# A change to a kernel

A Trainium2 kernel in Tile. Each change is traced through the code before it is run; then its result is given, and at the end why.

## The inputs

From the reference program:

~~~python
D_MODEL = 1024
BATCH = 1
SEQ = 512
DEPTH = 2
HEAD_DIM = 64
ROPE_THETA = 10000.0
RMS_EPS = 1e-6
NEG_INF = -1e30
FORCE_SCORE = 1e9
BAND_BLK = 128
DIL_GROUPS = ((128, 1), (512, 4), (2048, 16))
A_GROUPS = len(DIL_GROUPS)
A_HEADS = 4
A_WIDTH = A_GROUPS * A_HEADS * HEAD_DIM
A_OUT = A_HEADS * HEAD_DIM
NSA_HEADS = 8
NSA_KV = 2
NSA_REP = NSA_HEADS // NSA_KV
NSA_Q_WIDTH = NSA_HEADS * HEAD_DIM
NSA_KV_WIDTH = NSA_KV * HEAD_DIM
NSA_BRANCHES = 3
CMP_LEN = 32
CMP_STRIDE = 16
CMP_HID = 256
SEL_LEN = 64
SEL_TOPK = 16
SEL_QBLK = 64
WIN_LEN = 512
D_FF = 2816
CONV_W = 3
N_MOD = 6
IN_SIZES = (A_WIDTH, A_WIDTH, A_WIDTH, NSA_Q_WIDTH,
            NSA_KV_WIDTH, NSA_KV_WIDTH, NSA_KV_WIDTH, NSA_KV_WIDTH, NSA_KV_WIDTH, NSA_KV_WIDTH,
            NSA_HEADS * NSA_BRANCHES, D_MODEL, D_MODEL)
N_IN = sum(IN_SIZES)
kernel_name = 'hybrid_dilated_nsa_convffn_adaln_block'
_drawn_inputs = setup_inputs
def setup_inputs(seed: int = 0) -> dict:
    key = jax.random.key(seed)
    ks = jax.random.split(key, 24)
    f32 = jnp.float32
    D = D_MODEL
    def nrm(k, shape, std):
        return jax.random.normal(k, shape, f32) * std
    return {
        'x': nrm(ks[0], (BATCH, SEQ, D), 1.0),
        'c': nrm(ks[1], (BATCH, D), 1.0),
        'norm1_g': 1.0 + nrm(ks[2], (DEPTH, D), 0.02),
        'norm2_g': 1.0 + nrm(ks[3], (DEPTH, D), 0.02),
        'final_g': 1.0 + nrm(ks[4], (D,), 0.02),
        'w_mod': nrm(ks[5], (DEPTH, D, N_MOD * D), 0.5 * D ** -0.5),
        'b_mod': nrm(ks[6], (DEPTH, N_MOD * D), 0.01),
        'w_in': nrm(ks[7], (DEPTH, D, N_IN), D ** -0.5),
        'cmp_pe_k': nrm(ks[8], (DEPTH, CMP_LEN, HEAD_DIM), 0.1),
        'cmp_pe_v': nrm(ks[9], (DEPTH, CMP_LEN, HEAD_DIM), 0.1),
        'cmp_w1_k': nrm(ks[10], (DEPTH, CMP_LEN * HEAD_DIM, CMP_HID), (CMP_LEN * HEAD_DIM) ** -0.5),
        'cmp_w2_k': nrm(ks[11], (DEPTH, CMP_HID, HEAD_DIM), CMP_HID ** -0.5),
        'cmp_w1_v': nrm(ks[12], (DEPTH, CMP_LEN * HEAD_DIM, CMP_HID), (CMP_LEN * HEAD_DIM) ** -0.5),
        'cmp_w2_v': nrm(ks[13], (DEPTH, CMP_HID, HEAD_DIM), CMP_HID ** -0.5),
        'w_br_a': nrm(ks[14], (DEPTH, A_OUT, D), A_OUT ** -0.5),
        'w_br_b': nrm(ks[15], (DEPTH, NSA_Q_WIDTH, D), NSA_Q_WIDTH ** -0.5),
        'w_out': nrm(ks[16], (DEPTH, D, D), D ** -0.5),
        'w_up': nrm(ks[17], (DEPTH, D, 2 * D_FF), D ** -0.5),
        'conv_w': nrm(ks[18], (DEPTH, CONV_W, 2 * D_FF), 0.5),
        'conv_b': nrm(ks[19], (DEPTH, 2 * D_FF), 0.01),
        'w_down': nrm(ks[20], (DEPTH, D_FF, D), D_FF ** -0.5),
    }
def setup_inputs(seed=0):
    import zlib
    import numpy as np
    out = dict(_drawn_inputs(seed))
    spreads = {}
    factors = {'norm1_g': 8.0,
     'norm2_g': 8.0,
     'final_g': 2.875,
     'b_mod': 6.003,
     'cmp_pe_k': 8.0,
     'cmp_pe_v': 7.875,
     'cmp_w1_k': 4.229,
     'cmp_w2_k': 4.299,
     'conv_b': 8.0}
    for name, (base, spread) in spreads.items():
        noise = np.random.default_rng([zlib.crc32(name.encode()), seed]).standard_normal(out[name].shape)
        drawn = base * np.exp(spread * noise) if base else spread * noise
        out[name] = jnp.asarray(drawn.astype(out[name].dtype))
    for name, factor in factors.items():
        out[name] = (out[name] * factor).astype(out[name].dtype)
    return out
~~~

## The kernel

This version passes the check below. Parts that the changes do not touch are left out, as marked.

~~~python
from contextlib import ExitStack, contextmanager
from itertools import chain
import numpy as np
import concourse.bass as bass
import concourse.tile as tile
from concourse import mybir
from concourse._compat import with_exitstack
F32 = mybir.dt.float32
F32R = mybir.dt.float32r
AF = mybir.ActivationFunctionType
ALU = mybir.AluOpType
AX = mybir.AxisListType
P = 128
S = 512
D = 1024
NB = S // P
KD = D // P
DEPTH = 2
HD = 64
DFF = 2816
NF = DFF // P
NU = 2 * NF
NCMP = 31
NEG = -1e30
EPS = 1e-6
LATER = 0
FIRST_PE = 2
MV = (True, True)
FREE = 7
FILL2, FILL3 = .4, 6
LEFT = 4
NSA_W = 48 + 40 * FILL2 + 12 * FILL3
PREP1 = 3
WARM = 256
C_TRI = 0
C_G0 = C_TRI + 512
C_G2 = C_G0 + 256
C_CM = C_G2 + P
C_VAL = C_CM + 4 * 32
C_COSN = C_VAL + 4
C_SINN = C_COSN + 256
C_COSP = C_SINN + 256
C_SINP = C_COSP + 256
C_END = C_SINP + 256
def shape_constants():
# ... lines 46 to 48 left out
    tri = np.where(k <= q, 0.0, NEG)
    t[:, C_TRI + 384:C_TRI + 512] = tri
    t[:, C_G0:C_G0 + P] = np.where(k >= q, 0.0, NEG)
    t[:, C_G0 + P:C_G0 + 2 * P] = tri
    t[:, C_G2:C_G2 + P] = np.where((k <= q) & ((q - k) % 4 == 0), 0.0, NEG)
    n = np.arange(32)
# ... lines 55 to 67 left out
    idn = np.concatenate([np.eye(P), np.ones((P, P))], 1).astype(np.float32)
    return {"consts": t, "idn": idn}
def part(gen, n, context):
    for i in range(n):
        with context():
            next(gen, None)
        if i % 2:
            yield
def together(*gens):
    gens = list(gens)
    while gens:
        for g in list(gens):
            if next(g, gens) is gens:
                gens.remove(g)
class Trunk:
    KEEP = dict(st=3, wh=2, wl=2, h=16, tmp=3)
    SLOTS = {
        "Y": dict(o=8, dq=14, cst=1),
        "AT": dict(a=14, v=4, p=8, pt=4, dk=6, mac=1, mss=2, z32=1, sig=1, sall=2, sw=2, sz=1, stN=1, stP=1,
                   s16=4, hid=1, hidT=1, w2=1, vc=1, den=8, nm=8),
        "ME": dict(yy=20, m=16, gate=2, xn=4),
        "FF": dict(act=44, gate=2, wr=16),
        "ST": dict(macc=8, ms=20, ws=16),
    }
    WIDE = ("wr", "ms", "macc", "ws")
    def __init__(self, ctx, tc, io, dbg=None):
        self.tc, self.nc, self.io, self.dbg = tc, tc.nc, io, dbg or {}
        self.tags = {}
        self.n = 0
        self.keep = ctx.enter_context(tc.tile_pool(name="keep", bufs=1, side="right"))
        self.ps = None
        self.psum(4)
        ctx.callback(lambda: self.ps.close())
        self.dr = ctx.enter_context(tc.tile_pool(name="dr", bufs=1, space=bass.MemoryType.DRAM))
    @contextmanager
    def scope(self, name):
        with self.tc.tile_pool(name=name, bufs=1, side="left", reuse_waits="tile") as pool:
            old = dict(self.tags)
            for tag, n in self.SLOTS[name].items():
                self.tags[tag] = (pool, n // 2 if tag in self.WIDE else n)
            yield
            self.tags = old
    def t(self, tag, shape, dt=F32, bufs=None):
        self.n += 1
        pool, n = self.tags.get(tag, (self.keep, bufs or self.KEEP.get(tag)))
        return pool.tile(shape, dt, tag=tag, name=f"{tag}_{self.n}", bufs=n)
    def psum(self, n):
        if self.ps:
            self.ps.close()
        self.n += 1
        self.ps = ExitStack()
        self.psp = self.ps.enter_context(self.tc.tile_pool(name=f"ps{self.n}", bufs=1, space=bass.MemoryType.PSUM, reuse_waits="tile"))
        self.PBUFS = dict(mm=n, at=8 - n)
    def pt(self, tag, shape=None):
        self.n += 1
        return self.psp.tile(shape or [P, 512], F32, tag=tag, name=f"p{tag}_{self.n}", bufs=self.PBUFS[tag])
    def dump(self, name, ap):
        if name in self.dbg:
            self.nc.sync.dma_start(self.dbg[name], ap)
    def load_x(self, b, half):
        self.x[b, half] = self.t("h", [P, 512])
        self.nc.sync.dma_start(self.x[b, half], self.xd[b * P:(b + 1) * P, half * 512:half * 512 + 512])
# ... lines 130 to 193 left out
    def load_consts(self):
        self.cst = self.t("cst", [P, C_END])
        self.nc.sync.dma_start(self.cst, self.io["consts"])
    @contextmanager
    def later(self, on=True):
        if on:
            with self.tc.high_priority(offset=-LATER):
                yield
        else:
            yield
    def mod_sum(self, l, g, c0, n, tags, out, vector=True):
        nc, io = self.nc, self.io
        acc = self.t(tags[0], [P, n])
# ... lines 207 to 222 left out
    def mod_cols(self, acc, p):
        for j in range(p.shape[-1]):
            self.nc.tensor.matmul(p[:, j:j + 1], acc[:, j * P:(j + 1) * P], self.ones[:, 0:1], start=True, stop=True)
    def mod_part(self, l, g, c0, n, tags, vector=True):
        acc = []
        yield from self.mod_sum(l, g, c0, n, tags, acc, vector)
        p = self.pt("at")[:, 0:n // P]
        self.mod_cols(acc[0], p)
        return p, self.bmc(l, g, c0 // P, n // P)
    def first_mod(self, AB):
        nc, io = self.nc, self.io
        def sums(c0, n, out):
            tags = ("macc", "ms")
            for _ in zip(self.mod_sum(0, 1, c0, n, tags, out), self.mod_sum(0, 0, c0, n, tags, out, False)):
                yield
# ... lines 238 to 259 left out
        for i, (c0, n) in enumerate(chunks):
# ... lines 261 to 270 left out
            A, B = AB[0][:, k:k + m], AB[1][:, k:k + m]
# ... lines 272 to 279 left out
    def warm(self):
        p = self.pt("at")
        for b in range(NB):
            for half in range(2):
                self.nc.tensor.matmul(p[:, 0:WARM], self.ident, self.x[b, half][:, 0:WARM], start=True, stop=True)
    def mod_scale(self, l, which, A, c0, n, tags, vector=True):
        nc = self.nc
        A = A[:, c0 // P:(c0 + n) // P]
        p, b = yield from self.mod_part(l, 3 * which + 1, c0, n, tags, vector)
        nc.vector.tensor_tensor(A, p, b, op=ALU.add)
        nc.vector.scalar_tensor_tensor(A, A, 1.0, self.ngc(l, which, c0 // P, n // P), op0=ALU.add, op1=ALU.mult)
    def mod_shift(self, l, which, B, c0, n, tags, vector=True):
        p, b = yield from self.mod_part(l, 3 * which, c0, n, tags, vector)
        self.nc.vector.tensor_tensor(B[:, c0 // P:(c0 + n) // P], p, b, op=ALU.add)
    def mod_affine(self, l, which, AB, c0, n, tags, vector=True):
        yield from self.mod_scale(l, which, AB[0], c0, n, tags, vector)
        yield from self.mod_shift(l, which, AB[1], c0, n, tags, vector)
    def new_AB(self):
        return self.t("modA", [P, KD], bufs=3), self.t("modB", [P, KD], bufs=3)
    def gate_row(self):
        self.n += 1
        return self.dr.tile([D], F32, tag="gd", name=f"gd{self.n}", bufs=2)
    def mod_gate(self, l, which, row, n, tags, vector=True):
        nc = self.nc
        gc = self.t("gcol", [P, KD], bufs=2)
        for c0 in range(0, D, n):
            p, b = yield from self.mod_part(l, 3 * which + 2, c0, n, tags, vector)
            nc.vector.tensor_tensor(gc[:, c0 // P:(c0 + n) // P], p, b, op=ALU.add)
        nc.sync.dma_start(row.rearrange("(k p) -> p k", p=P), gc)
    def row_bc(self, row, tag="gate"):
        out = []
        for half in range(2):
            g = self.t(tag, [P, 512])
            self.nc.sync.dma_start(g, row[half * 512:half * 512 + 512].partition_broadcast(P))
            out.append(g)
        return out
    def rstd(self, b, scratch):
        nc = self.nc
        ss = self.t("ss", [P, 2], bufs=4)
        for half in range(2):
            nc.scalar.activation(scratch[half], self.x[b, half], AF.Square, accum_out=ss[:, half:half + 1])
        nc.vector.tensor_tensor(ss[:, 0:1], ss[:, 0:1], ss[:, 1:2], op=ALU.add)
        nc.vector.tensor_scalar(ss[:, 0:1], ss[:, 0:1], 1.0 / D, EPS, op0=ALU.mult, op1=ALU.add)
        r = self.t("rs", [P, 1], bufs=4)
        nc.gpsimd.tensor_tensor(r, ss[:, 0:1], self.nhalf, op=ALU.pow)
        return r
    def norm_rows(self, blocks, tag):
        out = []
        for b in blocks:
            xn = [self.t(tag, [P, 512]) for _ in range(2)]
            r = self.rstd(b, xn)
            for half in range(2):
                self.nc.vector.tensor_scalar(xn[half], self.x[b, half], r, None, op0=ALU.mult)
            out.append(xn)
        return out
    def norm_chunk(self, xn, k, b0, AB, HL):
# ... lines 336 to 342 left out
        A, B = AB[0][:, k:k + 1], AB[1][:, k:k + 1]
# ... lines 344 to 347 left out
    def new_H(self):
        H = ([], [])
        for k in range(KD):
            for x in H:
                x.append(self.t("h", [P, S], F32R))
        return H
    def norm(self, AB, tag):
        xn = self.norm_rows((0, 1), tag)
        H = self.new_H()
        for k in range(6):
            self.norm_chunk(xn, k, 0, AB, H)
        xm = self.norm_rows((2, 3), tag)
        for k in (6, 7):
            self.norm_chunk(xn, k, 0, AB, H)
        for k in range(KD):
            self.norm_chunk(xm, k, 2, AB, H)
        return H
    @contextmanager
    def in_order(self):
        traced = self.nc.cur_bb.bb.instructions
        start = len(traced)
        yield
        for ins in self.nc.cur_bb.bb.instructions[start:]:
            if ins.engine == mybir.EngineType.PE:
                if self.last is not None:
                    self.tc.add_manual_dep(ins, self.last.name, mybir.DependencyInfo(
                        mybir.DependencyClass.NoSync, mybir.DependencyReason.DATA), reason="in order")
                self.last = ins
    def split(self, st, shape, tags=("wh", "wl")):
        hi = self.t(tags[0], shape, F32R)
        lo = self.t(tags[1], shape, F32R)
        self.nc.scalar.activation(hi, st, AF.Copy)
        self.nc.vector.tensor_sub(lo, st, hi.bitcast(F32))
        return hi, lo
    def w_tok(self, src, k0, nk, segs, N, tags=("wh", "wl")):
        st = self.t("st", [P, nk, N])
        off = 0
        for c0, c1 in segs:
            self.nc.sync.dma_start(st[:, :, off:off + c1 - c0],
                                   src[k0 * P:(k0 + nk) * P, c0:c1].rearrange("(k p) c -> p k c", p=P))
            off += c1 - c0
        return self.split(st, [P, nk, N], tags)
    def mm3(self, out, sh, sl, mh, ml, first, last):
        nc = self.nc
        nc.tensor.matmul(out, sh, mh, start=first, stop=False)
        nc.tensor.matmul(out, sh, ml, start=False, stop=False)
        nc.tensor.matmul(out, sl, mh, start=False, stop=last)
    def proj_steps(self, src, segs, H, evac, perm=False, tags="mm", resident=0, rtag=None, order=((0, 1), (2, 3)),
                   wtags=("wh", "wl"), ahead=False):
        N = sum(b - a for a, b in segs)
# ... lines 398 to 403 left out
        def mm(b, k, w, e):
            s = slice(b, S, 4) if perm else slice(b * P, (b + 1) * P)
            self.mm3(ps[b][:, :N], H[0][k][:, s], H[1][k][:, s], w[0][:, e, :], w[1][:, e, :], k == 0, k == nk - 1)
# ... lines 407 to 427 left out
    def proj_tok(self, *args, **kw):
        for _ in self.proj_steps(*args, **kw):
            pass
    def proj_feat(self, src, c0, H, out):
        wh, wl = self.w_tok(src, 0, KD, [(c0, c0 + P)], P)
        for k in range(KD):
            self.mm3f(out, wh[:, k], wl[:, k], H[0][k], H[1][k], k == 0, k == KD - 1)
    def proj_feat_halves(self, src, cols, H, tags, nk=KD):
        ws = []
        for c0 in cols:
            parts = [self.w_tok(src, k0, nk, [(c0, c0 + P)], P, tags) for k0 in range(0, KD, nk)]
            ws.append([[w[e][:, k] for w in parts for k in range(nk)] for e in range(2)])
        ps = [self.pt("mm") for _ in cols]
        for half in range(2):
            s = slice(half * 256, half * 256 + 256)
            for (wh, wl), p in zip(ws, ps):
                for k in range(KD):
                    self.mm3f(p[:, s], wh[k], wl[k], H[0][k][:, s], H[1][k][:, s], k == 0, k == KD - 1)
        return ps
    def mm3f(self, out, wh, wl, hh, hl, first, last):
        nc = self.nc
        nc.tensor.matmul(out, wh, hh, start=first, stop=False)
        nc.tensor.matmul(out, wh, hl, start=False, stop=False)
        nc.tensor.matmul(out, wl, hh, start=False, stop=last)
    def rope_terms(self, a, m, src, cosc, sinc, b, nh):
        nc = self.nc
        co = self.cst[:, cosc + b * HD:cosc + (b + 1) * HD]
        si = self.cst[:, sinc + b * HD:sinc + (b + 1) * HD]
        s4 = src.rearrange("p (h u f) -> p h u f", u=2, f=32)
        si4 = si.rearrange("p (u f) -> p u f", u=2)[:, None, :, :].to_broadcast([P, nh, 2, 32])
        nc.vector.tensor_tensor(m.rearrange("p (h u f) -> p h u f", u=2, f=32), s4[:, :, ::-1, :], si4, op=ALU.mult)
        co3 = co[:, None, :].to_broadcast([P, nh, HD])
        nc.vector.tensor_tensor(a.rearrange("p (h f) -> p h f", f=HD), src.rearrange("p (h f) -> p h f", f=HD), co3, op=ALU.mult)
    def qs_pair(self, blocks, tag):
        nc = self.nc
        p = self.pt("at")
        for b in range(NB):
            nc.tensor.transpose(p[:, b * P:(b + 1) * P], blocks[b], self.ident)
        out = []
        for h in range(2):
            o = self.t(tag, [P, S], F32R)
            a, z = slice(h * 64, h * 64 + 64), slice(64 - h * 64, 128 - h * 64)
            nc.scalar.activation(o[a, :], p[a, :], AF.Copy)
            nc.vector.tensor_sub(o[z, :], p[a, :], o[a, :].bitcast(F32))
            out.append(o)
        return out
    def k_dup(self, blocks, tag):
        nc = self.nc
        p = self.pt("at")
        for b in range(NB):
            nc.tensor.transpose(p[:, b * P:(b + 1) * P], blocks[b].rearrange("p u d -> p (u d)"), self.ident)
        kh = self.t(tag, [P, S], F32R)
        kl = self.t(tag, [P, S], F32R)
        nc.scalar.activation(kh, p, AF.Copy)
        nc.vector.tensor_sub(kl, p, kh.bitcast(F32))
        return kh, kl
    def softmax_rows(self, ps, mask, pout, negm, den):
        nc = self.nc
        nc.vector.tensor_tensor_reduce(out=pout, in0=ps, in1=mask, scale=-0.125, scalar=3e38, op0=ALU.add, op1=ALU.min,
                                       accum_out=negm)
        nc.scalar.activation(pout, pout, AF.Exp, bias=negm, scale=-1.0, accum_out=den)
    def hilo(self, src, hi, lo, scale=1.0):
        nc = self.nc
        nc.scalar.activation(hi, src, AF.Copy, scale=scale)
        if scale == 1.0:
            nc.vector.tensor_sub(lo, src, hi.bitcast(F32))
        else:
            nc.vector.scalar_tensor_tensor(lo, src, scale, hi.bitcast(F32), op0=ALU.mult, op1=ALU.subtract)
    def dil_proj(self, l, H, g, **kw):
        nc, W = self.nc, self.io["w_in"][l]
        qk = [self.t("dq", [P, 512]) for b in range(NB)]
        kd = [self.t("dq", [P, 4, 2, HD]) for b in range(NB if g == 0 else 0)]
        def ev(b, p):
            nc.scalar.activation(qk[b], p, AF.Copy)
            tmp = self.t("tmp", [P, 512])
            self.rope_terms(qk[b], tmp, qk[b], C_COSP if g else C_COSN, C_SINP if g else C_SINN, b, 8)
            if g:
                nc.vector.tensor_add(qk[b], qk[b], tmp)
                return
            x, m = (z[:, 256:].rearrange("p (h f) -> p h f", f=HD)[:, :, None, :].to_broadcast([P, 4, 2, HD]) for z in (qk[b], tmp))
            nc.gpsimd.tensor_tensor(kd[b], x, m, op=ALU.add)
            nc.vector.tensor_add(qk[b][:, 0:256], qk[b][:, 0:256], tmp[:, 0:256])
        return qk, kd, self.proj_steps(W, [(256 * g, 256 * g + 256), (768 + 256 * g, 1024 + 256 * g)], H, ev, perm=g > 0, **kw)
    def dil_heads(self, g, qk, kd, V, out):
        nc, cst = self.nc, self.cst
        st = self.stN if g == 0 else self.stP[:, :, g - 1, :]
        qs, pps, pos = {}, {}, {}
        def probs(h):
            if h % 2 == 0:
                qs[h], qs[h + 1] = self.qs_pair([qk[b][:, h * HD:(h + 2) * HD] for b in range(NB)], "dk")
            kh, kl = self.k_dup([kd[b][:, h] for b in range(NB)], "dk")
            q = qs.pop(h)
            pps[h] = []
            for bb in range(2):
                p = self.pt("at", [P, 2, 256])
                pp = self.t("p", [P, 2, 256])
                for e in range(2):
                    b = 2 * bb + e
                    c0 = P if b == 0 else 0
                    ks = slice((b - 1) * P + c0, (b + 1) * P)
                    nc.tensor.matmul(p[:, e, c0:], q[:, b * P:(b + 1) * P], kh[:, ks], start=True, stop=False)
                    nc.tensor.matmul(p[:, e, c0:], q[:, b * P:(b + 1) * P], kl[:, ks], start=False, stop=True)
                for e in range(2):
                    b = 2 * bb + e
                    c0 = P if b == 0 else 0
                    self.softmax_rows(p[:, e, c0:], cst[:, C_G0 + c0:C_G0 + 256], pp[:, e, c0:],
                                      st[:, b, h:h + 1], st[:, b, 4 + h:5 + h])
                pps[h].append(pp)
        def probs_pair(h, bb):
            if bb == 0:
                c = slice(h * HD, (h + 2) * HD)
                pq, pk = self.pt("at"), self.pt("at")
                for b in range(NB):
                    nc.tensor.transpose(pk[:, b * P:(b + 1) * P], qk[b][:, 256 + h * HD:256 + (h + 2) * HD], self.ident)
                for b in range(NB):
                    nc.tensor.transpose(pq[:, b * P:(b + 1) * P], qk[b][:, h * HD:(h + 2) * HD], self.ident)
                for u in range(2):
                    r = slice(u * HD, (u + 1) * HD)
                    for x, (kh, kl) in enumerate(self.kz):
                        self.hilo(pk[r, x * 256:x * 256 + 256].rearrange("p (b t) -> p b t", b=2), kh[r, :, u], kl[r, :, u])
                qs[h] = self.t("dk", [P, S], F32R), self.t("dk", [P, S], F32R)
                self.hilo(pq, *qs[h])
                pps[h] = []
            (kh, kl), (qh, ql) = self.kz[bb], qs[h]
            mask = cst[:, C_TRI + 384:C_TRI + 512] if g == 1 else cst[:, C_G2:C_G2 + P]
            p = self.pt("at", [P, 2, 2, P])
            pp = self.t("p", [P, 2, 2, P])
            for e in range(2):
                b = 2 * bb + e
                self.mm3(p[:, e], qh[:, b * P:(b + 1) * P], ql[:, b * P:(b + 1) * P], kh[:, e], kl[:, e], True, True)
            for e in range(2):
                for u in range(2):
                    self.softmax_rows(p[:, e, u], mask, pp[:, e, u], st[:, 2 * bb + e, h + u:h + u + 1], st[:, 2 * bb + e, 4 + h + u:5 + h + u])
            pps[h].append(pp)
        def values(h):
            u = h % 2
            if u == 0:
                pos[h // 2] = self.pt("at", [P, NB, 2, HD])
            po = pos[h // 2]
            vs = lambda b: V[b][:, h * HD:(h + 1) * HD]
            if g == 0:
                for bb in range(2):
                    pp = pps[h][bb]
                    pd = self.pt("at", [P, 2, 2, P])
                    td = self.t("pt", [P, 2, 2, P])
                    for e in range(2):
                        for c in range(2):
                            if bb + e + c:
                                nc.tensor.transpose(pd[:, e, c], pp[:, e, c * P:(c + 1) * P], self.ident)
                    if bb == 0:
                        nc.scalar.activation(td[:, 0, 1], pd[:, 0, 1], AF.Copy)
                        nc.scalar.activation(td[:, 1], pd[:, 1], AF.Copy)
                    else:
                        nc.scalar.activation(td, pd, AF.Copy)
                    for e in range(2):
                        b = 2 * bb + e
                        if b:
                            nc.tensor.matmul(po[:, b, u], td[:, e, 0], vs(b - 1), start=True, stop=False)
                        nc.tensor.matmul(po[:, b, u], td[:, e, 1], vs(b), start=b == 0, stop=True)
            else:
                pd = self.pt("at", [P, NB, P])
                td = self.t("pt", [P, NB, P])
                for b in range(NB):
                    nc.tensor.transpose(pd[:, b], pps[h - u][b // 2][:, b % 2, u], self.ident)
                nc.scalar.activation(td, pd, AF.Copy)
                for b in range(NB):
# ... lines 594 to 609 left out
    def values0(self, l, H):
        nc = self.nc
        V0 = [v[:, e] for v in (self.t("v", [P, 2, 256]) for _ in range(2)) for e in range(2)]
        sig = self.t("sig", [P, NB, 24], bufs=1)
        def ev(b, p):
            nc.scalar.activation(sig[:, b, :], p[:, 256:280], AF.Tanh, scale=0.5)
            nc.scalar.activation(V0[b], p[:, 0:256], AF.Copy)
        yield V0
        yield from self.proj_steps(self.io["w_in"][l], [(1536, 1792), (3584, 3608)], H, ev, ahead=True)
        nc.vector.tensor_scalar(sig, sig, 1.0, 0.5, op0=ALU.add, op1=ALU.mult)
        self.sg = sig.rearrange("p b (h r) -> p b h r", r=3)
    def values12(self, l, H):
        V12 = [self.t("v", [P, 512]) for b in range(NB)]
        yield [v[:, 0:256] for v in V12], [v[:, 256:512] for v in V12]
        yield from self.proj_steps(self.io["w_in"][l], [(1792, 2304)], H,
                                   lambda b, p: self.nc.scalar.activation(V12[b], p, AF.Copy), perm=True)
    def dil_combine(self, l, O):
        nc = self.nc
        sd = self.dr.tile([S, 24], F32, tag="sd", name=f"sd{l}", bufs=1)
# ... lines 629 to 663 left out
    def cmp_proj(self, l, H, tags):
        return self.proj_feat_halves(self.io["w_in"][l], (2816, 2944), H, tags)
    def cmp_steps(self, l, H, ps, wtags):
        w = [self.w_tok(self.io["w_in"][l], 0, 2, [(2816, 3072)], 256, wtags)]
        yield
        for k0 in range(0, KD, 2):
            wh, wl = w.pop()
            if k0 + 2 < KD:
                w.append(self.w_tok(self.io["w_in"][l], k0 + 2, 2, [(2816, 3072)], 256, wtags))
            for k in (k0, k0 + 1):
                for m, p in enumerate(ps):
                    c = slice(m * P, (m + 1) * P)
                    self.mm3f(p, wh[:, k - k0, c], wl[:, k - k0, c], H[0][k], H[1][k], k == 0, k == KD - 1)
            yield
# ... lines 678 to 694 left out
    def compress(self, l, T2, KC):
        nc, io = self.nc, self.io
        for which in "kv":
            hl = []
            for t2 in T2[which]:
                for c in range(2):
                    x = t2[:, 4 * c:4 * c + 4].rearrange("p a g n -> p a (g n)")
                    w = self.t("a", [P, 4, P], F32R)
                    self.hilo(x, w[:, :, 0:64], w[:, :, 64:P])
                    hl.append(w)
            ph = self.pt("at")[:, 0:256]
            for j in range(8):
                w1 = self.w_tok(io["cmp_w1_" + which][l], 2 * j, 2, [(0, 256)], 256, ("a", "a"))
                for a in range(2):
                    x = 2 * j + a
                    for e in range(2):
                        nc.tensor.matmul(ph, hl[x // 4][:, x % 4], w1[e][:, a], start=x + e == 0, stop=x + e == 16)
                if j % 4 == 3:
                    yield
            hid = self.t("hid", [64, 256], bufs=1)
            low = self.t("tmp", [64, 256])
            nc.scalar.activation(low, ph[64:P], AF.Copy)
            nc.vector.tensor_tensor(low, ph[0:64], low, op=ALU.add)
            nc.scalar.activation(hid, low, AF.Tanh, scale=0.5)
            nc.vector.scalar_tensor_tensor(hid, hid, 1.0, low, op0=ALU.add, op1=ALU.mult)
            pt = self.pt("at")
            for c in range(2):
                nc.tensor.transpose(pt[:, c * 64:c * 64 + 64], hid[:, c * P:(c + 1) * P], self.ident[0:64, 0:64])
            hT = self.t("hidT", [P, 2, 64], bufs=1)
            nc.vector.tensor_scalar(hT, pt[:, 0:128].rearrange("p (c n) -> p c n", c=2), 0.5, None, op0=ALU.mult)
            w2 = self.t("w2", [P, 2, 2, HD], bufs=1)
            for c in range(2):
                nc.sync.dma_start(w2[:, :, c, :], io["cmp_w2_" + which][l].rearrange("(k p) c -> p k c", p=P))
            po = self.pt("at")
            if which == "k":
                for c in range(2):
                    nc.tensor.matmul(po[:, 0:64], w2[:, c].rearrange("p u d -> p (u d)"), hT[:, c], start=c == 0, stop=c == 1)
                KC["k"] = self.t("z32", [P, 2, 32], bufs=1)
                nc.vector.tensor_copy(KC["k"], po[:, 0:64].rearrange("p (g n) -> p g n", g=2))
            else:
                for g in range(2):
                    for c in range(2):
                        nc.tensor.matmul(po[0:32, g * HD:(g + 1) * HD], hT[:, c, g * 32:(g + 1) * 32], w2[:, c, 0], start=c == 0, stop=c == 1)
                vc = self.t("vc", [32, 2, P], F32R, bufs=1)
                self.hilo(po[0:32, 0:128].rearrange("p (g d) -> p g d", g=2), vc[:, :, 0:HD], vc[:, :, HD:P])
                KC["v"] = vc
            yield
    def nsa_keys(self, l, H, V, kd):
        nc = self.nc
        for b in range(NB):
# ... lines 745 to 748 left out
        def ev(b, p):
            kk = self.t("tmp", [P, 256])
            v = p.rearrange("p (r s c) -> p r s c", r=2, s=2)
            nc.scalar.activation(kk.rearrange("p (r c) -> p r c", r=2), v[:, :, 0, :], AF.Copy)
            vv = v[:, :, 1, :].rearrange("p r (g d) -> p r g d", g=2)
            nc.scalar.activation(V[b][:, :, :, 0:HD], vv, AF.Copy)
            nc.vector.tensor_sub(V[b][:, :, :, HD:P], vv, V[b][:, :, :, 0:HD].bitcast(F32))
            tmp = self.t("tmp", [P, 512])[:, 0:256]
            self.rope_terms(kk, tmp, kk, C_COSN, C_SINN, b, 4)
            for g in range(2):
                x, m = (z.rearrange("p (r g d) -> p r g d", r=2, g=2)[:, :, g, None, :].to_broadcast([P, 2, 2, HD]) for z in (kk, tmp))
                nc.vector.tensor_tensor(kd[g, b // 2][:, b % 2], x, m, op=ALU.add)
        yield from self.proj_steps(self.io["w_in"][l], [(3072, 3584)], H, ev)
    def nsa_queries(self, l, H, KC, qr, PC):
        nc, cst, sg = self.nc, self.cst, self.sg
# ... lines 764 to 767 left out
        def ev(b, p):
            nc.scalar.activation(qn[b], p, AF.Copy)
            t, m = self.t("tmp", [P, 512]), self.t("tmp", [P, 512])
            self.rope_terms(t, m, qn[b], C_COSN, C_SINN, b, 8)
            for g in range(2):
                c = slice(g * 256, g * 256 + 256)
                nc.vector.tensor_tensor(qr[g, b // 2][:, b % 2], t[:, c], m[:, c], op=ALU.add)
        KZ = []
        for g in range(2):
            z = self.t("p", [P, 4, 4, 32])
            nc.gpsimd.memset(z, 0.0)
            for h in range(4):
                nc.gpsimd.tensor_copy(z[:, h, h], KC["k"][:, g])
            kz = [self.t("p", [P, 4, P], F32R) for _ in range(2)]
            self.hilo(z.rearrange("p a h n -> p a (h n)"), *kz)
            KZ.append(kz)
        yield from self.proj_steps(self.io["w_in"][l], [(2304, 2816)], H, ev)
        yield True
        for g in range(2):
            ps = self.pt("at")
            for hp in range(2):
                qs = self.qs_pair([qn[b][:, (2 * g + hp) * P:(2 * g + hp + 1) * P] for b in range(NB)], "dk")
                for u in range(2):
                    h = 2 * hp + u
                    for e in range(2):
                        nc.tensor.matmul(ps, KZ[g][e][:, h], qs[u], start=h + e == 0, stop=h + e == 4)
            st = self.t("tmp", [P, S])
            nc.scalar.activation(st, ps, AF.Copy)
            p = self.pt("at", [P, NB, 4, 32])
            for b in range(NB):
                nc.tensor.transpose(p[:, b].rearrange("p h n -> p (h n)"), st[:, b * P:(b + 1) * P], self.ident)
            pc = self.t("a", [P, NB, 4, 32])
            cm = cst[:, C_CM:C_CM + 128].rearrange("p (b n) -> p b n", b=4)[:, :, None, :].to_broadcast([P, NB, 4, 32])
            nc.vector.tensor_tensor(pc, p, cm, op=ALU.add)
            mx = self.t("s16", [P, NB, 4])
            nc.vector.tensor_reduce(mx, pc, op=ALU.max, axis=AX.X)
            nc.vector.tensor_tensor(pc, pc, mx[:, :, :, None].to_broadcast([P, NB, 4, 32]), op=ALU.subtract)
            nc.scalar.activation(pc, pc, AF.Exp, scale=0.125)
            den = self.t("s16", [P, NB, 4])
            nc.vector.tensor_reduce(den, pc, op=ALU.add, axis=AX.X)
            nc.vector.reciprocal(den, den)
            nc.vector.tensor_tensor(den, den, sg[:, :, 4 * g:4 * g + 4, 0], op=ALU.mult)
            nc.vector.tensor_tensor(den, den, cst[:, C_VAL:C_VAL + 4, None].to_broadcast([P, NB, 4]), op=ALU.mult)
            nc.vector.tensor_tensor(pc, pc, den[:, :, :, None].to_broadcast([P, NB, 4, 32]), op=ALU.mult)
            PC.append(pc)
            yield
    def nsa(self, KC, V, kd, qr, PC, y, gates):
        nc, cst, sg = self.nc, self.cst, self.sg
        KT, QS, OP = {}, {}, {}
        kt_tag, qs_tags = ("a", "dk"), (("a", "a"), ("dk", "mss"))
        def prep(g):
            for c in range(2):
                y.append(self.t("o", [P, S]))
            QS[g] = []
            for e in range(2):
                with self.in_order():
                    KT[g, e] = self.k_dup([kd[g, b // 2][:, b % 2, e] for b in range(NB)], kt_tag[g])
                yield
                with self.in_order():
                    QS[g] += self.qs_pair([qr[g, b // 2][:, b % 2, e * P:(e + 1) * P] for b in range(NB)], qs_tags[g][e])
                yield
        def scores(g, i, rs, out):
            n, m = P * (i + 1), max(4 // (i + 1) & ~1, 1)
            tri = cst[:, C_TRI + 512 - n:C_TRI + 512]
            den = self.t("den", [P, len(rs), 4])
            pps = []
            for e, r in enumerate(rs):
                kh, kl = KT[g, r]
                for h0 in range(0, 4, m):
                    p = self.pt("at", [P, m, n])
                    with self.in_order():
                        for u in range(m):
                            q = QS[g][h0 + u][:, i * P:(i + 1) * P]
                            nc.tensor.matmul(p[:, u], q, kh[:, :n], start=True, stop=False)
                            nc.tensor.matmul(p[:, u], q, kl[:, :n], start=False, stop=True)
                    pp = self.t("p", [P, m, n])
                    for u in range(m):
                        self.softmax_rows(p[:, u], tri, pp[:, u], self.t("nm", [P, 1]), den[:, e, h0 + u:h0 + u + 1])
                        out[r, h0 + u] = pp[:, u]
                    pps.append((e, h0, pp))
                    if len(pps) < len(rs) * 4 // m:
                        yield m * n
            w = self.t("den", [P, len(rs), 4])
            nc.vector.reciprocal(w, den)
            nc.vector.tensor_tensor(w, w, sg[:, i, 4 * g:4 * g + 4, 1 + rs[0]:2 + rs[-1]].rearrange("p h r -> p r h"), op=ALU.mult)
            for e, h0, pp in pps:
                if m == 4:
                    nc.vector.tensor_tensor(pp, pp, w[:, e, :, None].to_broadcast([P, 4, n]), op=ALU.mult)
                else:
                    for u in range(m):
                        nc.vector.tensor_scalar(pp[:, u], pp[:, u], w[:, e, h0 + u:h0 + u + 1], None, op0=ALU.mult)
            yield m * n
        def transposes(src, rows):
            p = self.pt("at")
            with self.in_order():
                for h in range(4):
                    nc.tensor.transpose(p[rows, h * P:(h + 1) * P], src(h), self.ident)
            th, tl = self.t("pt", [P, 512], F32R), self.t("pt", [P, 512], F32R)
            self.hilo(p[rows], th[rows], tl[rows])
            return th[rows], tl[rows]
        def values(g, i, rs, Ps):
            jobs = [(lambda h, r=r, j=j: Ps[r, h][:, j * P:(j + 1) * P], V[j][:, r, g, :], slice(0, P))
# ... lines 870 to 877 left out
                def products(tt, v=v, first=first, last=last):
                    with self.in_order():
                        for e in range(2):
                            nc.tensor.matmul(o, v, tt[e], start=first and e == 0, stop=last and e == 1)
                    if last:
                        finish(g, i, o)
                yield lambda src=src, rows=rows: transposes(src, rows), products
        def finish(g, i, o):
            ol = self.t("tmp", [P, 512])
            nc.scalar.activation(ol[0:64, :], o[64:128, :], AF.Copy)
            o4 = o.rearrange("p (c u q) -> p c u q", c=2, u=2)
            l4 = ol.rearrange("p (c u q) -> p c u q", c=2, u=2)
            for c in range(2):
                for u in range(2):
                    nc.vector.tensor_tensor(y[2 * g + c][u * 64:u * 64 + 64, i * P:(i + 1) * P], o4[0:64, c, u, :],
                                            l4[0:64, c, u, :], op=ALU.add)
        def fill(weight):
            weights.append(weight)
            self.due += weight * unit_fill
            with self.in_order():
                while self.due >= 1 and next(gates, gates) is not gates:
                    self.due -= 1
# ... lines 900 to 907 left out
        held = None
# ... lines 909 to 928 left out
    def gates(self, l, H, G):
        W = self.io["w_in"][l]
# ... lines 931 to 942 left out
    def merge(self, l, G, yA, yB):
        nc, io = self.nc, self.io
        M = ([], [])
        Y = []
# ... lines 947 to 974 left out
    def residual(self, src, Hs, row, rtag, spill=True):
        nc = self.nc
        new = self.dr.tile([S, D], F32, tag="xd", name=f"xd_{self.n}", bufs=2) if spill else None
# ... lines 978 to 983 left out
            def ev(b, p):
                if not gate:
                    gate.extend(self.row_bc(row))
                t = self.t("tmp", [P, 512])
                nc.vector.tensor_tensor(t, p, gate[half], op=ALU.mult)
                x = self.x[b, half]
                nc.vector.tensor_add(x, x, t)
                if spill:
                    nc.sync.dma_start(new[b * P:(b + 1) * P, cs], x)
# ... lines 993 to 996 left out
    def ffn_early(self, l, H):
        cols = (0, NF, 1, NF + 1)
        return dict(zip(cols, self.proj_feat_halves(self.io["w_up"][l], [c * P for c in cols], H, ("yy", "yy"), 4)))
    def ffn(self, l, H, act, early):
        nc, io = self.nc, self.io
        W = io["w_up"][l]
# ... lines 1003 to 1023 left out
    def run(self):
        nc, io = self.nc, self.io
        self.setup()
        AB = self.new_AB()
        for l in range(DEPTH):
            with self.scope("Y"):
                if l == 0:
                    with self.scope("ST"):
                        xn = self.norm_rows(range(NB), "dq")
                        H = self.new_H()
# ... lines 1034 to 1057 left out
                with self.scope("AT"):
                    self.stN, self.stP = self.t("stN", [P, NB, 8]), self.t("stP", [P, NB, 2, 8])
                    low = ("mac", "mss")
                    v0 = self.values0(l, H)
                    V0 = next(v0)
                    next(v0)
                    together(d0[2])
                    together(v0)
                    T2 = T2 or self.cmp_blocks(l, pc)
                    gate1, ABn = self.gate_row(), self.new_AB()
                    mods = chain(self.mod_gate(l, 0, gate1, 512, low, MV[0]), *(self.mod_affine(l, 1, ABn, c0, 512, low, MV[1]) for c0 in (0, 512)))
                    d1 = self.dil_proj(l, H, 1)
                    O0, O1, O2, KC, VN, kd, qr, PC, G, yB = [], [], [], {}, [], {}, {}, [], [], []
                    together(self.dil_heads(0, *d0[:2], V0, O0), d1[2], part(mods, 16, self.later))
                    v12 = self.values12(l, H)
                    V1, V2 = next(v12)
                    together(v12, self.compress(l, T2, KC), part(mods, 16, self.later))
                    AB = ABn
                    self.kz = [[self.t("a", [P, 2, 2, P], F32R) for _ in range(2)] for _ in range(2)]
                    for k in self.kz[0] + self.kz[1]:
                        nc.gpsimd.memset(k.bitcast(F32), 0.0)
                    d2 = self.dil_proj(l, H, 2)
                    together(self.dil_heads(1, *d1[:2], V1, O1), d2[2], part(mods, 16, self.later))
                    together(mods)
                    together(self.dil_heads(2, *d2[:2], V2, O2), self.nsa_keys(l, H, VN, kd))
                    queries = self.nsa_queries(l, H, KC, qr, PC)
                    while next(queries) is None:
                        pass
                    gates = self.gates(l, H, G)
                    sparse = self.nsa(KC, VN, kd, qr, PC, yB, gates)
                    next(sparse)
                    together(queries)
                    for _ in range(8 * FREE):
                        next(gates)
                    yA = self.dil_combine(l, (O0, O1, O2))
                    together(sparse)
                with self.scope("ME"):
                    M = self.merge(l, G, yA, yB)
                    together(self.residual(io["w_out"][l], M, gate1, "yy"))
                    H = self.norm(AB, "xn")
                    early = self.ffn_early(l, H)
            if l == 0 and "x1" in self.dbg:
                for b in range(NB):
                    for hf in range(2):
                        nc.sync.dma_start(self.dbg["x1"][b * P:(b + 1) * P, hf * 512:hf * 512 + 512], self.x[b, hf])
            with self.scope("FF"):
                act = ([], [])
                gate2 = self.gate_row()
                mods = [self.mod_gate(l, 1, gate2, 1024, ("wr", "wr"))]
                if l + 1 < DEPTH:
                    AB = self.new_AB()
                    mods.append(self.mod_affine(l + 1, 0, AB, 0, 1024, ("wr", "wr")))
                together(self.ffn(l, H, act, early), chain(*mods))
                together(self.residual(io["w_down"][l], act, gate2, "wr", l + 1 < DEPTH))
                if l + 1 < DEPTH:
                    H = self.norm(AB, "act")
# ... lines 1114 to 1123 left out
def trunk_kernel(ctx: ExitStack, tc: tile.TileContext, io, dbg=None):
    Trunk(ctx, tc, io, dbg).run()
_INS = ["x", "c", "norm1_g", "norm2_g", "final_g", "w_mod", "b_mod", "w_in", "cmp_pe_k", "cmp_pe_v",
        "cmp_w1_k", "cmp_w2_k", "cmp_w1_v", "cmp_w2_v", "w_br_a", "w_br_b", "w_out", "w_up",
        "conv_w", "conv_b", "w_down"]
def kernel(**inputs):
# ... lines 1130 to 1133 left out
    for name in _INS:
        a = np.ascontiguousarray(inputs[name])
        arrays[f"in_{name}_dram"] = a
        io[name] = nc.dram_tensor(f"in_{name}_dram", a.shape, mybir.dt.from_np(a.dtype), kind="ExternalInput").ap()
    for name, a in shape_constants().items():
        arrays[f"{name}_dram"] = a
        io[name] = nc.dram_tensor(f"{name}_dram", a.shape, F32, kind="ExternalInput").ap()
    io["out"] = nc.dram_tensor("out_0_dram", (1, S, D), F32, kind="ExternalOutput").ap()
# ... lines 1142 to 1146 left out
~~~

## The check

Each version is built for the chip and then run in the instruction-level simulator with its race detector on. The run must end, and the outputs must be finite and agree with the reference within bounds. A version can fail by a data race, a semaphore race, a deadlock, NaN or inf, wrong values, a read of memory that it has not written, or a refusal by the build. The simulator fills memory that was never written with NaN and refuses most reads of bytes that still belong to an earlier tile. Tile gives a tile its slot at its first write; tiles of one tag take their slots in the order in which the code first writes them, while other ready work may be reordered; a deadlock over slots is found when the kernel is built.

## Change 1, to the kernel above

~~~diff
--- before.py
+++ after.py
@@ -83,13 +83,13 @@
     KEEP = dict(st=3, wh=2, wl=2, h=16, tmp=3)
     SLOTS = {
         "Y": dict(o=8, dq=14, cst=1),
-        "AT": dict(a=14, v=4, p=8, pt=4, dk=6, mac=1, mss=2, z32=1, sig=1, sall=2, sw=2, sz=1, stN=1, stP=1,
+        "AT": dict(kz=4, a=10, v=4, p=8, pt=4, dk=6, mac=1, mss=2, z32=1, sig=1, sall=2, sw=2, sz=1, stN=1, stP=1,
                    s16=4, hid=1, hidT=1, w2=1, vc=1, den=8, nm=8),
         "ME": dict(yy=20, m=16, gate=2, xn=4),
         "FF": dict(act=44, gate=2, wr=16),
         "ST": dict(macc=8, ms=20, ws=16),
     }
-    WIDE = ("wr", "ms", "macc", "ws")
+    WIDE = ("wr", "ms", "macc", "ws", "kz")
     def __init__(self, ctx, tc, io, dbg=None):
         self.tc, self.nc, self.io, self.dbg = tc, tc.nc, io, dbg or {}
         self.tags = {}
@@ -471,13 +471,12 @@
             nc.vector.tensor_sub(o[z, :], p[a, :], o[a, :].bitcast(F32))
             out.append(o)
         return out
-    def k_dup(self, blocks, tag):
+    def k_dup(self, blocks, tag, out=None):
         nc = self.nc
         p = self.pt("at")
         for b in range(NB):
             nc.tensor.transpose(p[:, b * P:(b + 1) * P], blocks[b].rearrange("p u d -> p (u d)"), self.ident)
-        kh = self.t(tag, [P, S], F32R)
-        kl = self.t(tag, [P, S], F32R)
+        kh, kl = out or [self.t(tag, [P, S], F32R) for _ in range(2)]
         nc.scalar.activation(kh, p, AF.Copy)
         nc.vector.tensor_sub(kl, p, kh.bitcast(F32))
         return kh, kl
@@ -541,20 +540,20 @@
                     nc.tensor.transpose(pk[:, b * P:(b + 1) * P], qk[b][:, 256 + h * HD:256 + (h + 2) * HD], self.ident)
                 for b in range(NB):
                     nc.tensor.transpose(pq[:, b * P:(b + 1) * P], qk[b][:, h * HD:(h + 2) * HD], self.ident)
+                kh, kl = self.kz
                 for u in range(2):
                     r = slice(u * HD, (u + 1) * HD)
-                    for x, (kh, kl) in enumerate(self.kz):
-                        self.hilo(pk[r, x * 256:x * 256 + 256].rearrange("p (b t) -> p b t", b=2), kh[r, :, u], kl[r, :, u])
+                    self.hilo(pk[r].rearrange("p (b t) -> p b t", b=NB), kh[r, :, u], kl[r, :, u])
                 qs[h] = self.t("dk", [P, S], F32R), self.t("dk", [P, S], F32R)
                 self.hilo(pq, *qs[h])
                 pps[h] = []
-            (kh, kl), (qh, ql) = self.kz[bb], qs[h]
+            (kh, kl), (qh, ql) = self.kz, qs[h]
             mask = cst[:, C_TRI + 384:C_TRI + 512] if g == 1 else cst[:, C_G2:C_G2 + P]
             p = self.pt("at", [P, 2, 2, P])
             pp = self.t("p", [P, 2, 2, P])
             for e in range(2):
                 b = 2 * bb + e
-                self.mm3(p[:, e], qh[:, b * P:(b + 1) * P], ql[:, b * P:(b + 1) * P], kh[:, e], kl[:, e], True, True)
+                self.mm3(p[:, e], qh[:, b * P:(b + 1) * P], ql[:, b * P:(b + 1) * P], kh[:, b], kl[:, b], True, True)
             for e in range(2):
                 for u in range(2):
                     self.softmax_rows(p[:, e, u], mask, pp[:, e, u], st[:, 2 * bb + e, h + u:h + u + 1], st[:, 2 * bb + e, 4 + h + u:5 + h + u])
@@ -813,15 +812,17 @@
             yield
     def nsa(self, KC, V, kd, qr, PC, y, gates):
         nc, cst, sg = self.nc, self.cst, self.sg
-        KT, QS, OP = {}, {}, {}
+        KT, QS, OP, both = {}, {}, {}, []
         kt_tag, qs_tags = ("a", "dk"), (("a", "a"), ("dk", "mss"))
         def prep(g):
             for c in range(2):
                 y.append(self.t("o", [P, S]))
             QS[g] = []
+            KB = g == 0 and [self.t("kz", [P, 2, S], F32R) for _ in range(2)]
+            both.append(KB)
             for e in range(2):
                 with self.in_order():
-                    KT[g, e] = self.k_dup([kd[g, b // 2][:, b % 2, e] for b in range(NB)], kt_tag[g])
+                    KT[g, e] = self.k_dup([kd[g, b // 2][:, b % 2, e] for b in range(NB)], kt_tag[g], KB and [x[:, e] for x in KB])
                 yield
                 with self.in_order():
                     QS[g] += self.qs_pair([qr[g, b // 2][:, b % 2, e * P:(e + 1) * P] for b in range(NB)], qs_tags[g][e])
@@ -831,6 +832,28 @@
             tri = cst[:, C_TRI + 512 - n:C_TRI + 512]
             den = self.t("den", [P, len(rs), 4])
             pps = []
+            if i == 0 and both[g]:
+                for h0 in (0, 2):
+                    p = self.pt("at", [P, 2, 2, P])
+                    with self.in_order():
+                        for u in range(2):
+                            for e in range(2):
+                                nc.tensor.matmul(p[:, u], QS[g][h0 + u][:, 0:P], both[g][e][:, :, 0:P], start=e == 0, stop=e == 1)
+                    pp = self.t("p", [P, 2, 2, P])
+                    for u in range(2):
+                        for r in range(2):
+                            self.softmax_rows(p[:, u, r], tri, pp[:, u, r], self.t("nm", [P, 1]), den[:, r, h0 + u:h0 + u + 1])
+                            out[r, h0 + u] = pp[:, u, r]
+                    pps.append((h0, pp))
+                    if h0 == 0:
+                        yield 512
+                w = self.t("den", [P, 2, 4])
+                nc.vector.reciprocal(w, den)
+                nc.vector.tensor_tensor(w, w, sg[:, 0, 4 * g:4 * g + 4, 1:3].rearrange("p h r -> p r h"), op=ALU.mult)
+                for h0, pp in pps:
+                    nc.vector.tensor_tensor(pp, pp, w[:, :, h0:h0 + 2].rearrange("p r h -> p h r")[:, :, :, None].to_broadcast([P, 2, 2, P]), op=ALU.mult)
+                yield 512
+                return
             for e, r in enumerate(rs):
                 kh, kl = KT[g, r]
                 for h0 in range(0, 4, m):
@@ -1073,8 +1096,8 @@
                     V1, V2 = next(v12)
                     together(v12, self.compress(l, T2, KC), part(mods, 16, self.later))
                     AB = ABn
-                    self.kz = [[self.t("a", [P, 2, 2, P], F32R) for _ in range(2)] for _ in range(2)]
-                    for k in self.kz[0] + self.kz[1]:
+                    self.kz = [self.t("kz", [P, NB, 2, P], F32R) for _ in range(2)]
+                    for k in self.kz:
                         nc.gpsimd.memset(k.bitcast(F32), 0.0)
                     d2 = self.dil_proj(l, H, 2)
                     together(self.dil_heads(1, *d1[:2], V1, O1), d2[2], part(mods, 16, self.later))
~~~

### Trace

1. The hunks, in order.
   - `SLOTS["AT"]`: `a` goes from 14 to 10, and `kz=4` is new.
   - `WIDE` gains `kz`, so `scope` halves its count.
   - `k_dup` takes an optional pair of outputs.
   - `probs_pair`: `self.kz` becomes two tiles covering four blocks. The `x` loop goes, and `kh[:, e]` becomes `kh[:, b]`.
   - `prep`: for g=0, two `kz` tiles `[P, 2, S]` hold both branches' keys, and `both` records them.
   - `scores`: a new path for i=0 with one 256-column product per head and split half.
   - `run`: `self.kz` is two tiles `[P, NB, 2, P]`, memset to zero.

2. Space and slots of `kz`. `self.tags[tag] = (pool, n // 2 if tag in self.WIDE else n)` gives 2 slots. Each tile has 4·2·128 = 1024 fp32 = 4096 bytes per partition, and `[P, 2, S]` is also 4096. So `kz` takes 8192 bytes and `a` takes 10·2048 = 20480, in all 28672. The old `a` took 14·2048 = 28672. Growth is zero.

3. Can a `kz` slot be waited on for ever? The order of first writes is: memset of the two `self.kz` tiles, then the two KB tiles. KB is first written in `k_dup` during `prep(0)`. It needs the last matmuls of `dil_heads(2, ...)` that read `self.kz`. `run` issues those in `together(self.dil_heads(2, ...), ...)`, before `self.nsa` is even created. They need nothing from KB. The `in_order` chain binds only instructions traced inside it, and the `dil_heads` products printed here are outside. The wait points backwards in the code. It closes. Layer 1 opens a fresh `AT` scope.

4. Is `a=10` enough?
   - Around the dilated groups the old code held four `a` tiles for `self.kz`. These are gone, so whatever else lives there had 10 and still has 10.
   - In `nsa` the old g=0 path took four `a` tiles for KT (two per e) and four for QS. Now only QS's four remain, alongside the two `pc` tiles. The count falls by four, as the pool does.
   - `compress` is earlier than `self.kz` and gained nothing in return. There `hl` holds 4 tiles, each `w_tok` pair takes 2, and a pair is free after its four matmuls. For the second `which`, the first four `hl` tiles are dead after j=7. Thus 4 + 2 = 6 at the least, leaving 4 for prefetch or others.
   - The tags of `T2` are in `cmp_blocks`, which is left out. Even if its four tiles lay in `a`, the sum would be 10. No printed line makes a cycle.

5. `probs_pair`, the key writes. For u=0, `r` is 0:64 and `pk[r].rearrange("p (b t) -> p b t", b=NB)` is [64, 4, 128]. The target `kh[r, :, u]` is [64, 4, 128] with step 256 between blocks. For u=1 both start at partition 64. So block b's row for u holds head u's keys in its own 64 partitions. The other 64 partitions must be zero. Who writes them? `for k in self.kz: nc.gpsimd.memset(k.bitcast(F32), 0.0)` covers both whole tiles, and no later write touches the off-half. The source bank is one: 512 fp32. ScalarE and VectorE may read PSUM, and the subtraction has only one PSUM input.

6. `probs_pair`, the products. For bb=0, b = 0, 1; for bb=1, b = 2, 3. `kh[:, b]` is [P, 2, P], and the old `self.kz[bb]` at `e` was that same block. The output `p[:, e]` is 256 columns of one bank. Each `mm3` starts and ends its group before the next begins, so a later `first_mm` clearing the bank's bits, as the Trainium skill's PSUM page states, harms no open sum. For the next head pair the hilo writes overwrite keys read by the previous pair's bb=1. Tile tracks that write-after-read on the tile, and no index is hidden from it.

7. `k_dup` with `out`. For g=1, `KB = g == 0 and [...]` is False, then `KB and [...]` is False, and `out or [...]` allocates two `dk` tiles as before. For g=0, `[x[:, e] for x in KB]` gives two [P, 512] views: hi of branch e and lo of branch e. `kh.bitcast(F32)` on a slice has the form already used with `V[b][:, :, :, 0:HD].bitcast(F32)`. `dil_heads` calls it with no `out`. `KT[0, e]` remains a pair of [P, S] views, so i = 1..3 read `kh[:, :n]` unchanged.

8. Could the new path run before branch 1's keys exist? It reads `both[g][e][:, :, 0:P]`, where `e` is hi or lo and the middle index is the branch. The driver of `prep` and `scores` is left out. The old path's first trip at i=0 had m=4 and read `QS[g][0..3]`. `QS[g][2]` and `[3]` appear only in prep's e=1 pass, after `KT[g, 1]` in that pass. So any order that let the old code run has both branches traced before. `both[g]` also relies on `prep(0)` starting before `prep(1)`. The printed code does not contradict that order, and `PREP1` names a delayed second one.

9. Shapes at i=0, g=0. `QS[g][h0 + u][:, 0:P]` is a [128, 128] stationary, with q's hi and lo halves on the two partition halves. The moving operand [P, 2, 128] has duplicated keys. The sum over e of 2 products equals the old kh and kl pair. The output `p[:, u]` is [P, 2, 128], 256 columns; two u fill 512, one bank. u=0's group ends before u=1's starts, and `in_order` holds that order.

10. Softmax and scaling. `pp[:, u, r]` is [P, 128]; `tri` has n=128; `den[:, r, h0 + u]` covers r=0,1 and h=0..3 over both h0, all eight entries before `reciprocal`. This fills `den` only if `rs` is (0, 1). The call is left out. The old i=0 path needed two banks and two `p` tiles for that pair, and the same two are used now. `sg[:, 0, ..., 1:3]` equals `1 + rs[0]:2 + rs[-1]` for it. A shorter `rs` would be out of bounds in `den`, but no printed line gives one.

11. The product `w[:, :, h0:h0 + 2].rearrange("p r h -> p h r")` broadcast to [P, 2, 2, P] gives w[r, h0+u] at (u, r). That matches `pp`'s order, with three free dims as `pc` already uses. `out[r, h0 + u]` is the same view that is scaled in place, before the final yield.

12. Counts per call: two `at` banks, two `p`, eight `nm`, two `den`, and yields of 512 twice, as the old path gave with len(rs)=2. So `fill` receives the same weights. `return` ends the generator where the old loop ended.

13. Weighing. No certain fault follows from the printed lines. The riskiest new access is the moving read `both[g][e][:, :, 0:P]`; step 8 closes its data, and `k_dup` writes both branches under those views. What stays open is the unseen `rs` at i=0 and the unseen users of `a`. The forecast is a pass.

Verdict before the run: it passes the check (chance of passing: 85 in 100).

### Result

The version passed the check.

## Why change 1 passed

A near version deadlocked:

~~~text
DeadlockException: Deadlock detected!
Tile h_1163_4886 (needed by I-4887, InstDMACopy from kernel.py::129) is waiting for a slot of tag 'h' of pool 'keep' (bufs=16); all of that tag's slots are held by h_38_154, h_39_155, h_40_156, h_41_157, h_42_158, h_43_159, h_44_160, h_45_161, h_46_162, h_47_163, h_48_164, h_49_165, h_50_166, h_51_167, h_52_168, h_53_169.
Tile a_573_2660 (needed by I-2661, InstActivation from kernel.py::470) is waiting for a slot of tag 'a' of pool 'AT' (bufs=10); all of that tag's slots are held by a_469_2160, a_470_2161, a_471_2162, a_472_2163, a_564_2631, a_565_2632, a_567_2640, a_568_2643, a_570_2651, a_571_2652.
[cut]
~~~

From that version to this one (the hunks that bear on the fault; 2 others are left out):

~~~diff
--- before.py
+++ after.py
@@ -472,11 +472,10 @@
             out.append(o)
         return out
-    def k_dup(self, blocks, tag):
+    def k_dup(self, blocks, tag, out=None):
         nc = self.nc
         p = self.pt("at")
         for b in range(NB):
             nc.tensor.transpose(p[:, b * P:(b + 1) * P], blocks[b].rearrange("p u d -> p (u d)"), self.ident)
-        kh = self.t(tag, [P, S], F32R)
-        kl = self.t(tag, [P, S], F32R)
+        kh, kl = out or [self.t(tag, [P, S], F32R) for _ in range(2)]
         nc.scalar.activation(kh, p, AF.Copy)
         nc.vector.tensor_sub(kl, p, kh.bitcast(F32))
@@ -820,7 +819,9 @@
                 y.append(self.t("o", [P, S]))
             QS[g] = []
+            KB = g == 0 and [self.t("kz", [P, 2, S], F32R) for _ in range(2)]
+            both.append(KB)
             for e in range(2):
                 with self.in_order():
-                    KT[g, e] = self.k_dup([kd[g, b // 2][:, b % 2, e] for b in range(NB)], kt_tag[g])
+                    KT[g, e] = self.k_dup([kd[g, b // 2][:, b % 2, e] for b in range(NB)], kt_tag[g], KB and [x[:, e] for x in KB])
                 yield
                 with self.in_order():
~~~

The change could most easily have broken on slots of tag `a`, cut from 14 to 10. `prep(0)` stays inside the cut because `KB and [x[:, e] for x in KB]` hands `k_dup` views of the two `kz` tiles, and `out or [...]` then takes nothing from `a`.

The near version already has `a` with `bufs=10`, but in `prep(0)` its `k_dup` allocates both keys from `kt_tag[0]`, which is `a`. Its message names ten holders. The counter `self.n`, which `t` and `pt` both raise, places them: each `k_dup` and each `qs_pair` takes one number for its bank and two for its tiles. So `a_564`, `a_565`, `a_570` and `a_571` are the two key pairs, and `a_567` and `a_568` are the first `qs_pair`. `a_469` to `a_472` are four older tiles whose allocation is not printed. The eleventh, `a_573`, is wanted by `qs_pair`'s activation for the third query tile. The older four plus four keys and four queries make 12, against 10 slots. With the keys in `kz` the sum is 8. The two `pc` tiles would make 10 if all were live together.

The wait of tile `h_1163_4886` is likely a consequence: the stalled work leaves the old `h` tiles unreleased. The `kz` slots come free because the `dil_heads(2, ...)` products precede `nsa` in the code. The rule is the slot rule in the message: a tile waits until a slot of its tag is released.

On a chip. No chip run of this version is shown, and a pass in the simulator leaves that open.

The trace in hindsight. Step 4 decided it: "The count falls by four, as the pool does" is the balance that the near version lacks. One phrase there is incomplete as a count of `a`: "only QS's four remain, alongside the two `pc` tiles". The message shows four older `a` tiles, `a_469` to `a_472`, also held during `prep(0)`; the printed changes do not touch them, so the passing version likely holds them too, making 8 before any `pc`. Step 13 ranks the moving read as the riskiest access, whereas the near version's message points to the `a` slots. Steps 4, 8 and 10 rested partly on left-out lines: the users of `a`, the driver of `prep` and `scores`, and `rs`. The pass settles these doubts for the build and the simulator only.

To carry over. When a change cuts a tag's slots because tiles move to another tag, check that every allocation site has moved, and count all tiles still held at the tightest point, older ones included.
